# A change to a kernel

A Trainium2 kernel in raw Bass. Each change is traced through the code before it is run; then its result is given, and at the end why.

## The inputs

From the reference program:

~~~python
D_MODEL = 1024
BATCH = 1
SEQ = 1024
DEPTH = 2
CHUNK = 64
N_META = 16
HEAD_DIM = 64
N_GROUPS = 4
GROUP_W = D_MODEL // N_GROUPS
MIX_W = N_GROUPS * GROUP_W
CONV_K = 3
SWA_HEADS = GROUP_W // HEAD_DIM
SWA_KV_HEADS = SWA_HEADS // 2
SWA_GQA = SWA_HEADS // SWA_KV_HEADS
SWA_WINDOW = 128
SWA_WIN_CHUNKS = SWA_WINDOW // CHUNK
ROPE_THETA = 500000.0
ROPE_DIMS = HEAD_DIM // 4
RET_HEADS = GROUP_W // HEAD_DIM
RET_THETA = 10000.0
RET_EPS = 1e-6
RWKV_HEADS = GROUP_W // HEAD_DIM
DECAY_LORA = 32
A_LORA = 32
V_LORA = 32
G_LORA = 64
RWKV_GN_EPS = 64e-5
D_FF = 256 * round(8 * D_MODEL / 3 / 256)
LN_EPS = 1e-5
ALPHA = (2 * DEPTH) ** 0.25
BETA = (8 * DEPTH) ** -0.25
CONV_P = 3 * GROUP_W
SWA_P = SWA_HEADS * HEAD_DIM + 2 * SWA_KV_HEADS * HEAD_DIM
RET_P = 4 * GROUP_W
RWKV_SIZES = (GROUP_W, GROUP_W, GROUP_W, DECAY_LORA, A_LORA, G_LORA)
RWKV_P = sum(RWKV_SIZES)
IN_SIZES = (CONV_P, SWA_P, RET_P, RWKV_P)
IN_P = sum(IN_SIZES)
~~~

The reference program's inputs, by name, type and shape:

~~~text
x: float32 [1, 1024, 1024]
meta_tokens: float32 [16, 1024]
ln_in_g: float32 [1024]
ln_in_b: float32 [1024]
w_in: float32 [2, 1024, 3200]
conv_w: float32 [2, 3, 256]
swa_sinks: float32 [2, 4]
rwkv_mu: float32 [2, 896]
rwkv_w0: float32 [2, 256]
rwkv_w_up: float32 [2, 32, 256]
rwkv_a0: float32 [2, 256]
rwkv_a_up: float32 [2, 32, 256]
rwkv_g_up: float32 [2, 64, 256]
rwkv_k_k: float32 [2, 256]
rwkv_k_a: float32 [2, 256]
rwkv_r_k: float32 [2, 4, 64]
rwkv_gn_w: float32 [2, 256]
rwkv_gn_b: float32 [2, 256]
rwkv_v0: float32 [1, 256]
rwkv_v_down: float32 [1, 256, 32]
rwkv_v_up: float32 [1, 32, 256]
w_out: float32 [2, 1024, 1024]
ln1_g: float32 [2, 1024]
ln1_b: float32 [2, 1024]
ffn_w_up: float32 [2, 1024, 5632]
ffn_conv_w: float32 [2, 3, 5632]
ffn_w_down: float32 [2, 2816, 1024]
ln2_g: float32 [2, 1024]
ln2_b: float32 [2, 1024]
~~~

## The kernel

This version passes the check below. Parts that the changes do not touch are left out, as marked.

~~~python
from contextlib import ExitStack
import concourse.bass as bass
import numpy as np
from concourse import mybir
F32 = mybir.dt.float32
ALU = mybir.AluOpType
ACT = mybir.ActivationFunctionType
AX = mybir.AxisListType
DEPTH, D, META, SEQ = 2, 1024, 16, 1024
TOK = META + SEQ
P = 128
KD = D // P
D_FF = 2816
KF = D_FF // P
HD = 64
ALPHA = (2 * DEPTH) ** 0.25
LN_EPS, RET_EPS, GN_EPS = 1e-5, 1e-6, 64e-5
DECAY_SCALE = float(np.exp(-0.5))
TILES = [(0, META)] + [(META + P * j, P) for j in range(SEQ // P)]
NT = len(TILES)
GROUPS = 3
PER_GROUP = NT // GROUPS
CHUNKS = [(0, 348), (348, 348), (696, 344)]
NCH = len(CHUNKS)
SLOTS = 3
NEG = -1e30
IN_TILES = ["r0", "r1", "k0", "k1", "v0", "v1", "lo", "cc0", "cx0", "cb0", "cc1", "cx1", "cb1",
            "rq0", "rq1", "rk0", "rk1", "rv0", "rv1", "rg0", "rg1", "sq0", "sq1", "sk", "sv"]
FEATURES = IN_TILES[:13] + ["lw0", "lw1", "la0", "la1", "lg0", "lg1", "lt", "lv0", "lv1",
                            "ss0", "bo0", "ss1", "bo1"] \
    + IN_TILES[13:21] + ["pq0", "pq1", "pk0", "pk1"] + IN_TILES[21:25] + ["tq0", "tq1", "tk"]
FI = {name: i for i, name in enumerate(FEATURES)}
NF = len(FEATURES)
NUP = 2 * KF
N_IN = len(IN_TILES)
UNIQUE = N_IN + KD + NUP + KF
USES = list(range(N_IN)) + [N_IN + k for _ in range(GROUPS) for k in range(KD)] \
    + [N_IN + KD + m for m in range(NUP)] + [N_IN + KD + NUP + k for _ in range(GROUPS) for k in range(KF)]
NUSE = len(USES)
assert NUSE % SLOTS == 0 and NT % GROUPS == 0
USE_OUT, USE_UP, USE_DOWN = N_IN, N_IN + GROUPS * KD, N_IN + GROUPS * KD + NUP
VECTOR_STEPS = 242
LEVELS = 5
LEVELS_OF = [3] + [LEVELS] * (NT - 1)
LEVEL_BASE = [sum(LEVELS_OF[j % 2:j:2]) for j in range(NT)]
NLEV_OF = [sum(LEVELS_OF[b::2]) for b in range(2)]
RWKV_LAG = 9
CHAIN = 2 * (NT - 1)
C_SIZES = dict(ident=128, ones=128, permS=128, permR=128, maskML=256, lvl=LEVELS * 128, m2=128, m2T=128,
               i64=64, reset=TOK, alphaI=128, dmask=512, qdec=256, kdec=256, kdecM=256, glen=4, swmask=192,
               eps=3, one=1)
C_AT = {}
for _n, _s in C_SIZES.items():
    C_AT[_n] = sum(C_SIZES[m] for m in C_AT)
NC_COLS = sum(C_SIZES.values())
P_SIZES = dict(mu=7, w0=2, a0=2, v0=2, k_k=2, k_a=2, r_k=2, gn_w=2, gn_b=2, conv=6, ffn=3 * NUP, sink=4,
               up=256, vdown=64, vup=256)
P_AT = {}
for _n, _s in P_SIZES.items():
    P_AT[_n] = sum(P_SIZES[m] for m in P_AT)
NP_COLS = sum(P_SIZES.values())
ROWS, RW = 18, TOK + 2
MIXER_END = KD * TOK
STAGE = 6400
def staggered(tile_program, count, lag):
    live = []
    started = rounds = 0
    while live or started < count:
        if started < count and rounds == started * lag:
            live.append(tile_program(started))
            started += 1
        live = [prog for prog in live if next(prog, "ended") != "ended"]
        rounds += 1
def build(nc, x, meta, weights, params, lnp, consts, tables, out, stop=99):
    with ExitStack() as ctx:
        def sb(name, cols):
            return ctx.enter_context(nc.sbuf_tensor(name, [P, cols], F32))
        def sem(name):
            return ctx.enter_context(nc.semaphore(name))
# ... lines 80 to 86 left out
        mixT = pool_[:, 0:MIXER_END].rearrange("p (k t) -> p k t", k=KD)
        rows = pool_[:, MIXER_END:MIXER_END + ROWS * RW].rearrange("p (k t) -> p k t", k=ROWS)
# ... lines 89 to 93 left out
        def flat_rows(r, n):
            return pool_[:, MIXER_END + r * RW:MIXER_END + r * RW + n]
        def c(name, n=None):
            a = C_AT[name]
            return con[:, a:a + (n or C_SIZES[name])]
        def pc(name, i=0):
            a = P_AT[name] + i
            return par[:, a:a + 1]
        def row(r, a=0, n=TOK):
            return rows[:, r, 2 + a:2 + a + n]
        ident = c("ident")
        psum = ctx.enter_context(nc.psum_tensor("psum", [P, 8, 512], F32))
        def bank(b):
            return psum[:, b, :]
        at = [0]
        def small_cols(n):
            at[0] += n
            return small[:, at[0] - n:at[0]]
# ... lines 112 to 118 left out
        mx, nm, rsum, es, den, rden = (small_cols(4) for _ in range(6))
        sk4 = small_cols(4)
        def st(a, n):
            return stage[:, a:a + n]
        def rwkv_set(buf):
            return dict(
                BK=buf[:, 0:512].rearrange("p (t m k) -> p t m k", t=2, m=2),
                Vt=buf[:, 512:768],
                X=buf[:, 768:1280].rearrange("p (h k) -> p h k", h=4),
                S1=buf[:, 1280:2304].rearrange("p (h m s) -> p h m s", h=4, m=2),
                S2=buf[:, 2304:3328].rearrange("p (h m s) -> p h m s", h=4, m=2),
                TT=buf[:, 3328:4352].rearrange("p (h m s) -> p h m s", h=4, m=2),
                Y1=buf[:, 4352:4864].rearrange("p (h s) -> p h s", h=4),
                AU=buf[:, 4864:5376].rearrange("p (h s) -> p h s", h=4),
                GT=buf[:, 5376:5632].rearrange("p (c t k) -> p c t k", c=2, t=2),
                Fs=buf[:, 5632:5888].rearrange("p (c t k) -> p c t k", c=2, t=2),
                ET=buf[:, 5888:6144].rearrange("p (t s) -> p t s", t=2))
        rw = [rwkv_set(st(0, 6144)), rwkv_set(pool_[:, 2 * TOK:2 * TOK + 6144])]
        Zb = st(6144, 256).rearrange("p (b t k) -> p b t k", b=2, t=2)
        rKt, rVt = st(0, 256), st(256, 256)
        rSM = st(512, 512).rearrange("p (h s) -> p h s", h=4)
        rS = st(1024, 128).rearrange("p (t k) -> p t k", t=2)
        Vs = st(0, NT * P).rearrange("p (j k) -> p j k", j=NT)
        SC = st(1152, 1024).rearrange("p (h s) -> p h s", h=4)
        PR = st(2176, 1024).rearrange("p (h s) -> p h s", h=4)
        PT = st(3200, 1024).rearrange("p (m h s) -> p m h s", m=2, h=4)
        Os = st(4224, 256)
# ... lines 146 to 149 left out
        N = dict(
# ... lines 151 to 161 left out
            a_rope=3, a_init=1, a_vt=NCH, a_vtc=NCH, a_sc=NT, a_scm=NT, a_max=NT, a_exp=NT, a_es=NT, a_rden=NT,
# ... lines 163 to 168 left out
        S = {name: sem(name) for name in N}
# ... lines 170 to 173 left out
        def apart(eng, value):
            eng.compute_val(value)
            eng.wait_ge(s_in, 48)
            return value
        def slot_read(i, eng, L):
            if i < USE_OUT:
                eng.wait_ge(S["feat_mm"], L * N["feat_mm"] + NCH * (FI[IN_TILES[i]] + 1))
            elif USE_UP <= i < USE_DOWN:
                eng.wait_ge(S["up_mm"], L * N["up_mm"] + NCH * (i - USE_UP + 1))
            else:
                ph, i0, K = (0, USE_OUT, KD) if i < USE_UP else (1, USE_DOWN, KF)
                gi, k = divmod(i - i0, K)
                if k == K - 1:
                    eng.wait_ge(S["tok_mm"], L * N["tok_mm"] + ph * NT + (gi + 1) * PER_GROUP)
                else:
                    eng.wait_ge(S["tok_k"], L * N["tok_k"] + ph * GROUPS * (KD - 1) + gi * (K - 1) + k + 1)
# ... lines 190 to 278 left out
        def _(a):
# ... lines 280 to 288 left out
            with a.Fori(0, DEPTH) as L:
                def evac(name, r, func=ACT.Copy, bias=None, parts=P, dst=None):
                    for ch, (t0, n) in enumerate(CHUNKS):
                        a.wait_ge(S["feat_mm"], L * N["feat_mm"] + FI[name] * NCH + ch + 1)
                        d = row(r, t0, n) if dst is None else dst[:, t0:t0 + n]
                        kw = {} if bias is None else dict(bias=bias[:parts])
                        act(d[:parts], psum[:parts, ch, :n], func, **kw).then_inc(S["feat_ready"], 1)
                def heads_out(j, n, *banks):
                    for hh, b in enumerate(banks):
                        ins = act(Ybuf[:n, j * 256:(j + 1) * 256].rearrange("p (t h k) -> p t h k", t=2, h=2)[:, :, hh],
                                  b[:n, 0:128].rearrange("p (t k) -> p t k", t=2), ACT.Copy)
                    return ins
# ... lines 301 to 397 left out
                for j, (t0, n) in enumerate(TILES):
                    a.wait_ge(S["r_tr"], L * N["r_tr"] + j + 1)
                    act(rVt[:n], bank(4)[:n, 0:256], ACT.Copy).then_inc(S["r_vc"], 1)
                    a.wait_ge(S["r_o"], L * N["r_o"] + j + 1)
                    heads_out(j, n, bank(7), bank(4)).then_inc(S["r_oc"], 1)
                a.wait_ge(S["r_oc"], L * N["r_oc"] + NT)
                act(flat_rows(0, NT * 256), Ybuf, ACT.Square).then_inc(S["r_sq"], 1)
                a.wait_ge(S["r_ssq"], L * N["r_ssq"] + 1)
                act(s2, s1, ACT.Sqrt, bias=eps_ret, scale=1.0 / HD).then_inc(S["r_sd"], 1)
                if stop <= 3:
                    return
# ... lines 409 to 415 left out
                for b in range(NCH):
                    js = range(4 * b, min(4 * b + 4, NT))
                    a.wait_ge(S["a_vt"], L * N["a_vt"] + b + 1)
                    for j in js:
                        n = TILES[j][1]
                        ins = act(Vs[:n, j, :], bank(3 + b)[:n, (j % 4) * P:(j % 4 + 1) * P], ACT.Copy)
                    ins.then_inc(S["a_vtc"], 1)
                for j, (t0, n) in enumerate(TILES):
                    a.wait_ge(S["a_max"], L * N["a_max"] + j + 1)
                    for h in range(4):
                        ins = act(PR[:n, h, :], SC[:n, h, :], ACT.Exp, bias=nm[:n, h:h + 1],
                                  accum_out=rsum[:n, h:h + 1])
                    ins.then_inc(S["a_exp"], 1)
                    act(es[:n], sk4[:n], ACT.Exp).then_inc(S["a_es"], 1)
                    a.wait_ge(S["a_pt"], L * N["a_pt"] + j + 1)
                    for m in range(2):
                        ins = act(PT[:, m, :, :n], bank(5 + m).rearrange("p (h s) -> p h s", h=4)[:, :, :n], ACT.Copy)
                    ins.then_inc(S["a_ptc"], 1)
                    a.wait_ge(S["a_oT"], L * N["a_oT"] + j + 1)
                    act(mixT[:, 2:4, t0:t0 + n],
                                      bank(7)[:, 256:512].rearrange("p (t s) -> p t s", t=2)[:, :, :n], ACT.Copy).then_inc(S["a_mix"], 1)
                if stop <= 4:
                    return
                def ln_part(ph, q):
                    t0, n = TILES[q]
                    i = ph * NT + q
                    a.wait_ge(S["ln_mv"], L * N["ln_mv"] + i + 1)
                    act(sd[:n], mv[:n, 1:2], ACT.Sqrt, bias=eps_ln[:n]).then_inc(S["ln_sd"], 1)
                    a.wait_ge(S["ln_T"], L * N["ln_T"] + i + 1)
                    for b in range(2):
                        ins = act(hT[:, 4 * b:4 * b + 4, t0:t0 + n],
                                  bank(6 + b).rearrange("p (k t) -> p k t", k=4)[:, :, :n], ACT.Copy)
                    ins.then_inc(S["ln_hT"], 1)
# ... lines 449 to 468 left out
        def _(pe):
# ... lines 470 to 480 left out
            with pe.Fori(0, DEPTH) as L:
# ... lines 482 to 484 left out
                def at(value, few=False):
                    return apart(pe, value) if narrow[0] or few else value
                def next_slot():
                    i = use[0]
                    use[0] += 1
                    pe.wait_ge(S[f"slot{i % SLOTS}_loaded"], L * N[f"slot{i % SLOTS}_loaded"] + 16 * (i // SLOTS + 1))
                    return slots[:, i % SLOTS, :]
                def chunk_free(f, ready):
                    if f >= NCH:
                        pe.wait_ge(S[ready], L * N[ready] + f - NCH + 1)
                def feature(name, pairs, parts=P):
                    for ch, (t0, n) in enumerate(CHUNKS):
                        chunk_free(FI[name] * NCH + ch, "feat_ready")
                        for k, (lhsT, rhs) in enumerate(pairs):
                            ins = mm(psum[:parts, ch, :n], lhsT, rhs[:, t0:t0 + n], start=k == 0,
                                     stop=k == len(pairs) - 1)
                        ins.then_inc(S["feat_mm"], 1)
                    return ins
                def projection_in(name):
                    w = next_slot()
                    for ch, (t0, n) in enumerate(CHUNKS):
                        chunk_free(FI[name] * NCH + ch, "feat_ready")
                        for k in range(KD):
                            ins = mm(psum[:, ch, :n], w[:, k * P:(k + 1) * P], hT[:, k, t0:t0 + n],
                                     start=k == 0, stop=k == KD - 1)
                        ins.then_inc(S["feat_mm"], 1)
# ... lines 511 to 532 left out
                def transpose(dst, src, n):
                    return pe.transpose(dst, src, ident[:n, :n])
# ... lines 535 to 551 left out
                    def scores(lhs_row, b, hh):
                        pb = 64 * hh
                        for ct in range(2):
                            dst = bank(b).rearrange("p (t m s) -> p t m s", t=2, m=2)[:n, ct, :, :n]
                            ins = mm(dst, rows[pb:pb + 64, lhs_row + ct, 2 + t0:2 + t0 + n],
                                     rows[pb:pb + 64, ct:ct + 8:7, 2 + t0:2 + t0 + n], start=True, stop=True)
                        return ins
# ... lines 559 to 626 left out
                    def y_out(h):
                        return bank(b0 + 2 + h % 2)[:, 256 * (h % 2) + h // 2 * HD:256 * (h % 2) + (h // 2 + 1) * HD]
# ... lines 629 to 675 left out
                for j, (t0, n) in enumerate(TILES):
                    narrow[0] = j == 0
                    if j:
                        pe.wait_ge(S["r_state"], at(L * N["r_state"] + j))
                        pe.wait_ge(S["r_oc"], at(L * N["r_oc"] + j))
                    for ct in range(2):
                        transpose(bank(3)[:n, ct * P:(ct + 1) * P], row(2 + ct, t0, n), P)
                        ins = transpose(bank(4)[:n, ct * P:(ct + 1) * P], row(4 + ct, t0, n), P)
                    ins.then_inc(S["r_tr"], 1)
                    if j:
                        pe.wait_ge(S["r_sm"], at(L * N["r_sm"] + j))
                    for h in range(4):
                        ct, pb = h // 2, 64 * (h % 2)
                        ins = mm(bank(5 + h % 2)[:n, ct * P:ct * P + n], rows[pb:pb + 64, 2 + ct, 2 + t0:2 + t0 + n],
                                 rows[pb:pb + 64, ct, 2 + t0:2 + t0 + n], start=True, stop=True)
                    ins.then_inc(S["r_sc"], 1)
                    pe.wait_ge(S["r_kc"], at(L * N["r_kc"] + j + 1))
                    pe.wait_ge(S["r_vc"], at(L * N["r_vc"] + j + 1))
                    pe.wait_ge(S["r_sm"], at(L * N["r_sm"] + j + 1))
                    for h in range(4):
                        ct, pb = h // 2, 64 * (h % 2)
                        o = bank(7 - 3 * (h % 2))[:n, ct * HD:(ct + 1) * HD]
                        ins = mm(o, rSM[:n, h, :n], rVt[:n, h * HD:(h + 1) * HD], start=True, stop=j == 0)
                        if j:
                            ins = mm(o,
                                     rows[pb:pb + 64, 12 + ct, 2 + t0:2 + t0 + n], rS[pb:pb + 64, ct, :],
                                     start=False, stop=True)
                    ins.then_inc(S["r_o"], 1)
                    for h in range(4):
                        ct, pb = h // 2, 64 * (h % 2)
                        ins = mm(bank(3)[pb:pb + 64, ct * HD:(ct + 1) * HD], rKt[:n, h * HD:(h + 1) * HD],
                                 rVt[:n, h * HD:(h + 1) * HD], start=True, stop=True)
                    ins.then_inc(S["r_kv"], 1)
                narrow[0] = True
# ... lines 710 to 724 left out
                for b in range(NCH):
                    for j in range(4 * b, min(4 * b + 4, NT)):
                        t0, n = TILES[j]
                        ins = transpose(bank(3 + b)[:n, (j % 4) * P:(j % 4 + 1) * P], row(3, t0, n), P)
                    ins.then_inc(S["a_vt"], 1)
                narrow[0] = True
                pe.wait_ge(S["a_rope"], at(L * N["a_rope"] + 3))
                pe.wait_ge(S["a_vtc"], at(L * N["a_vtc"] + NCH))
                for j, (t0, n) in enumerate(TILES):
                    narrow[0] = j == 0
                    if j:
                        pe.wait_ge(S["a_scm"], at(L * N["a_scm"] + j))
                    for h in range(4):
# ... lines 738 to 740 left out
                        dst = bank(3 + h // 2)[:n]
# ... lines 742 to 745 left out
                        if j > 1:
                            ins = mm(dst[:, o + 64:o + 256], q, rows[kv:kv + 64, 2, 2 + t0 - 64:2 + t0 + P],
                                     start=True, stop=True)
                    ins.then_inc(S["a_sc"], 1)
                    pe.wait_ge(S["a_exp"], at(L * N["a_exp"] + j + 1))
                    if j:
                        pe.wait_ge(S["a_ptc"], at(L * N["a_ptc"] + j))
                    for m in range(2):
                        for h in range(4):
                            ins = transpose(bank(5 + m)[:, h * P:h * P + n], PR[:n, h, m * P:(m + 1) * P], n)
                    ins.then_inc(S["a_pt"], 1)
                    pe.wait_ge(S["a_ptc"], at(L * N["a_ptc"] + j + 1))
                    if j:
                        pe.wait_ge(S["a_mix"], at(L * N["a_mix"] + j))
                    for h in range(4):
                        kv = 64 * (h // 2)
                        dst = bank(7)[:n, h * HD:(h + 1) * HD]
                        ins = mm(dst, PT[:META, 0, h, :n], Vs[:META, 0, kv:kv + 64], start=True, stop=j == 0)
                        if j > 1:
                            mm(dst, PT[64:128, 0, h, :n], Vs[64:128, j - 1, kv:kv + 64], start=False, stop=False)
                        if j:
                            ins = mm(dst, PT[:, 1, h, :n], Vs[:, j, kv:kv + 64], start=False, stop=True)
                    ins.then_inc(S["a_o"], 1)
                    pe.wait_ge(S["a_on"], at(L * N["a_on"] + j + 1))
                    for ct in range(2):
                        ins = transpose(bank(7)[:, 256 + ct * P:256 + ct * P + n], Os[:n, ct * P:(ct + 1) * P], n)
                    ins.then_inc(S["a_oT"], 1)
                if stop <= 4:
                    return
                def ln_transposes(ph, q):
                    t0, n = TILES[q]
                    narrow[0] = q == 0
                    i = ph * NT + q
                    pe.wait_ge(S["ln_b"], at(L * N["ln_b"] + i + 1))
                    if i:
                        pe.wait_ge(S["ln_hT"], at(L * N["ln_hT"] + i))
                    for k in range(KD):
                        ins = transpose(psum[:, 6 + k // 4, (k % 4) * P:(k % 4) * P + n],
                                        lnx[:n, q % 2, k * P:(k + 1) * P], n)
                    ins.then_inc(S["ln_T"], 1)
                    narrow[0] = False
# ... lines 787 to 830 left out
        def _(v):
# ... lines 832 to 850 left out
            with v.Fori(0, DEPTH) as L:
                v.wait_ge(S["layer_open"], L * N["layer_open"] + 1)
                steps = [0]
                def step(ins):
                    steps[0] += 1
                    return steps[0]
# ... lines 857 to 913 left out
                    step(v.tensor_copy(PCp[:, ct, 1:2], m7[:, META - 1:META]).then_inc(S["vec"], 1))
                    step(v.tensor_copy(PCp[:, ct, 2:18], m7[:, META + 63::64]).then_inc(S["vec"], 1))
# ... lines 916 to 995 left out
                def b36(t):
                    return t[:, :, None].broadcast_to([P, 36, HD])
                v.wait_ge(S["w_yc"], L * N["w_yc"] + NT)
                k = step(v.tensor_reduce(s1, Y3, AX.X, ALU.add).then_inc(S["vec"], 1))
# ... lines 1000 to 1028 left out
                for ct in range(2):
                    step(tt(row(12 + ct, 0, META), row(ct, 0, META), qd[:, ct, 0:META], ALU.mult).then_inc(S["vec"], 1))
                    tt(row(12 + ct)[:, META:].rearrange("p (c s) -> p c s", s=P),
                                    row(ct)[:, META:].rearrange("p (c s) -> p c s", s=P),
                                    qd[:, ct, None, :].broadcast_to([P, NT - 1, P]), ALU.mult).then_inc(S["r_qd"], 1)
                k = step(v.memset(Ybuf[:, 0:256], 0.0).then_inc(S["vec"], 1))
                v.wait_ge(S["vec"], L * N["vec"] + k)
                dm = c("dmask").rearrange("p (h s) -> p h s", h=4)
                for j, (t0, n) in enumerate(TILES):
                    v.wait_ge(S["r_tr"], L * N["r_tr"] + j + 1)
                    tt(rKt[:n], bank(3)[:n, 0:256], c("kdec" if j else "kdecM")[:n], ALU.mult).then_inc(S["r_kc"], 1)
                    v.wait_ge(S["r_sc"], L * N["r_sc"] + j + 1)
                    for hh in range(2):
                        ins = tt(rSM[:n, hh::2, :n],
                                 bank(5 + hh)[:, 0:256].rearrange("p (t s) -> p t s", t=2)[:n, :, :n],
                                 dm[:n, hh::2, :n], ALU.mult)
                    ins.then_inc(S["r_sm"], 1)
                    v.wait_ge(S["r_kv"], L * N["r_kv"] + j + 1)
                    kv = bank(3)[:, 0:128].rearrange("p (t k) -> p t k", t=2)
                    if j == 0:
                        v.tensor_copy(rS, kv).then_inc(S["r_state"], 1)
                    else:
                        v.wait_ge(S["r_state"], L * N["r_state"] + j)
                        for ct in range(2):
                            ins = stt(rS[:, ct], rS[:, ct], con[:, C_AT["glen"] + ct:C_AT["glen"] + ct + 1],
                                      kv[:, ct], ALU.mult, ALU.add)
                        ins.then_inc(S["r_state"], 1)
                v.wait_ge(S["r_sq"], L * N["r_sq"] + 1)
                v.tensor_reduce(s1, flat_rows(0, NT * 256).rearrange("p (g k) -> p g k", k=HD),
                                              AX.X, ALU.add).then_inc(S["r_ssq"], 1)
                v.wait_ge(S["r_sd"], L * N["r_sd"] + 1)
                k = step(v.reciprocal(s3, s2).then_inc(S["vec"], 1))
                v.wait_ge(S["vec"], L * N["vec"] + k)
                tt(Y3, Y3, b36(s3), ALU.mult).then_inc(S["r_norm"], 1)
                for j, (t0, n) in enumerate(TILES):
                    v.wait_ge(S["r_oT"], L * N["r_oT"] + j + 1)
                    tt(mixT[:, 4:6, t0:t0 + n],
                                     bank(3 + j % 2)[:, 0:256].rearrange("p (t s) -> p t s", t=2)[:, :, :n],
                                     rows[:, 6:8, 2 + t0:2 + t0 + n], ALU.mult).then_inc(S["r_mix"], 1)
                if stop <= 3:
                    return
                v.wait_ge(S["tab_loaded"], L * N["tab_loaded"] + 64)
                v.memset(SC, NEG).then_inc(S["a_init"], 1)
                for i, name in enumerate(["tq0", "tq1", "tk"]):
                    v.wait_ge(S["feat_ready"], L * N["feat_ready"] + NCH * (FI[name] + 1))
                    p_ = row(4 + i % 2)
                    k = step(tt(row(i), row(i), row(6), ALU.mult).then_inc(S["vec"], 1))
                    k = step(tt(p_, p_, row(7), ALU.mult).then_inc(S["vec"], 1))
                    v.wait_ge(S["vec"], L * N["vec"] + k)
                    tt(row(i), row(i), p_, ALU.add).then_inc(S["a_rope"], 1)
                v.wait_ge(S["a_init"], L * N["a_init"] + 1)
                for j, (t0, n) in enumerate(TILES):
                    v.wait_ge(S["a_sc"], L * N["a_sc"] + j + 1)
                    if j:
                        v.wait_ge(S["a_exp"], L * N["a_exp"] + j)
                        v.wait_ge(S["a_es"], L * N["a_es"] + j)
                    ps = psum[:n, 3:5, :].rearrange("p b (h s) -> p (b h) s", h=2)
                    ins = ts(SC[:n, :, 0:META], ps[:, :, 0:META], HD ** -0.5, None, ALU.mult)
                    if j:
                        o = 128 if j == 1 else 64
                        w = 256 - o
                        for h in range(4):
                            ins = stt(SC[:n, h, o:], ps[:, h, o:], HD ** -0.5, c("swmask")[:n, 192 - w:],
                                      ALU.mult, ALU.add)
                    ins.then_inc(S["a_scm"], 1)
                    v.wait_ge(S["a_scm"], L * N["a_scm"] + j + 1)
                    k = step(v.tensor_reduce(mx[:n], SC[:n], AX.X, ALU.max).then_inc(S["vec"], 1))
                    v.wait_ge(S["vec"], L * N["vec"] + k)
                    sink = par[:n, P_AT["sink"]:P_AT["sink"] + 4]
                    k = step(tt(mx[:n], mx[:n], sink, ALU.max).then_inc(S["vec"], 1))
                    v.wait_ge(S["vec"], L * N["vec"] + k)
                    k = step(ts(nm[:n], mx[:n], -1.0, None, ALU.mult).then_inc(S["vec"], 1))
                    v.wait_ge(S["vec"], L * N["vec"] + k)
                    tt(sk4[:n], sink, nm[:n], ALU.add).then_inc(S["a_max"], 1)
                    v.wait_ge(S["a_exp"], L * N["a_exp"] + j + 1)
                    v.wait_ge(S["a_es"], L * N["a_es"] + j + 1)
                    k = step(tt(den[:n], rsum[:n], es[:n], ALU.add).then_inc(S["vec"], 1))
                    v.wait_ge(S["vec"], L * N["vec"] + k)
                    v.reciprocal(rden[:n], den[:n]).then_inc(S["a_rden"], 1)
                    v.wait_ge(S["a_rden"], L * N["a_rden"] + j + 1)
                    v.wait_ge(S["a_o"], L * N["a_o"] + j + 1)
                    if j:
                        v.wait_ge(S["a_oT"], L * N["a_oT"] + j)
                    tt(Os[:n].rearrange("p (h k) -> p h k", h=4),
                                    bank(7)[:n, 0:256].rearrange("p (h k) -> p h k", h=4),
                                    rden[:n, :, None].broadcast_to([n, 4, HD]), ALU.mult).then_inc(S["a_on"], 1)
                if stop <= 4:
                    return
                v.wait_ge(S["a_mix"], L * N["a_mix"] + NT)
                v.memset(rows[:, 14:ROWS, 0:2], 0.0).then_inc(S["pads"], 1)
                def layer_norm(ph, q):
                    t0, n = TILES[q]
# ... lines 1121 to 1167 left out
def constants():
    con = np.zeros((P, NC_COLS), np.float64)
    def put(name, a):
        a = np.asarray(a, np.float64).reshape(a.shape[0], -1)
        con[:a.shape[0], C_AT[name]:C_AT[name] + a.shape[1]] = a
# ... lines 1173 to 1212 left out
    put("eps", np.tile([LN_EPS, RET_EPS, GN_EPS], (P, 1)))
    put("one", np.ones((P, 1)))
    pos = np.arange(TOK, dtype=np.float32)
    def rope(dim, theta):
        inv = (1.0 / (np.float32(theta) ** (np.arange(0, dim, 2, dtype=np.float32) / np.float32(dim)))).astype(np.float32)
        ang = (pos[None, :] * inv[:, None]).astype(np.float32).astype(np.float64)
        return np.cos(ang), np.sin(ang)
# ... lines 1220 to 1227 left out
def lay_out(i):
    a = {k: np.asarray(v) for k, v in i.items()}
    G = 256
# ... lines 1231 to 1235 left out
        tag, ct = (name, 0) if name in ("lo", "sk", "sv") else (name[:-1], int(name[-1]))
# ... lines 1237 to 1246 left out
    def put(name, v):
        p[:, :v.shape[1], P_AT[name]:P_AT[name] + v.shape[2]] = v
    def cols(v):
        return v.reshape(DEPTH, -1, P).transpose(0, 2, 1)
# ... lines 1251 to 1267 left out
def kernel(**inputs):
    import concourse.bacc as bacc
    from concourse.bass_utils import run_bass_kernel_spmd
    nc = bacc.Bacc("TRN2", target_bir_lowering=False, num_devices=1)
    arrays = {f"in_{k}": np.ascontiguousarray(v) for k, v in lay_out(inputs).items()}
    args = [nc.dram_tensor(k, v.shape, F32, kind="ExternalInput").ap() for k, v in arrays.items()]
    out = nc.dram_tensor("out_0", (1, SEQ, D), F32, kind="ExternalOutput").ap()
    build(nc, *args, out)
    r = run_bass_kernel_spmd(nc, [arrays], core_ids=[0])
    return r.results[0]["out_0"]
~~~

## The check

Each version is built for the chip and then run in the instruction-level simulator with its race detector on. The run must end, and the outputs must be finite and agree with the reference within bounds. A version can fail by a data race, a semaphore race, a deadlock, NaN or inf, wrong values, a read of memory that it has not written, or a refusal by the build. The simulator fills memory that was never written with NaN and refuses most reads of bytes that still belong to an earlier tile. The race detector takes semaphore waits and drains, with what follows from them, as order. Queue order serves between TensorE's matmuls and transposes, except in the row-tile case below; on another engine it does not order a compute instruction's write after an earlier compute instruction's read, whatever the distance. It also counts as data races, when nothing orders them, two engines on one PSUM bank and 32-partition quadrant, reads included; two matmuls from different row tiles of one tiling mode into one bank and quadrant; and two Pool instructions in which different Q7 cores both read or both write the same 16 partitions, the cores being counted from each operand's start partition. A wait on an engine's compute instruction covers its earlier compute instructions. Most reads of SBUF or PSUM bytes last written under another tensor's name are refused, padding included.

## Change 1, to the kernel above

~~~diff
--- before.py
+++ after.py
@@ -62,12 +62,12 @@
 ROWS, RW = 18, TOK + 2
 MIXER_END = KD * TOK
 STAGE = 6400
-def staggered(tile_program, count, lag):
+def staggered(tile_program, count, lag, newer_first=False):
     live = []
     started = rounds = 0
     while live or started < count:
         if started < count and rounds == started * lag:
-            live.append(tile_program(started))
+            live.insert(0 if newer_first else len(live), tile_program(started))
             started += 1
         live = [prog for prog in live if next(prog, "ended") != "ended"]
         rounds += 1
@@ -116,8 +116,7 @@
         rstd = small_cols(1)
         PCp = small_cols(36).rearrange("p (t c) -> p t c", t=2)
         s1, s2, s3 = small_cols(36), small_cols(36), small_cols(36)
-        mx, nm, rsum, es, den, rden = (small_cols(4) for _ in range(6))
-        sk4 = small_cols(4)
+        mx3, nm3, rsum3, es3, den3, rden3, sk43 = ([small_cols(4) for _ in range(3)] for _ in range(7))
         def st(a, n):
             return stage[:, a:a + n]
         def rwkv_set(buf):
@@ -135,14 +134,16 @@
                 ET=buf[:, 5888:6144].rearrange("p (t s) -> p t s", t=2))
         rw = [rwkv_set(st(0, 6144)), rwkv_set(pool_[:, 2 * TOK:2 * TOK + 6144])]
         Zb = st(6144, 256).rearrange("p (b t k) -> p b t k", b=2, t=2)
-        rKt, rVt = st(0, 256), st(256, 256)
-        rSM = st(512, 512).rearrange("p (h s) -> p h s", h=4)
-        rS = st(1024, 128).rearrange("p (t k) -> p t k", t=2)
+        rKt = [st(1024 * b, 256) for b in range(2)]
+        rVt = [st(1024 * b + 256, 256) for b in range(2)]
+        rSM = [st(1024 * b + 512, 512).rearrange("p (h s) -> p h s", h=4) for b in range(2)]
+        rS = st(2048, 128).rearrange("p (t k) -> p t k", t=2)
         Vs = st(0, NT * P).rearrange("p (j k) -> p j k", j=NT)
-        SC = st(1152, 1024).rearrange("p (h s) -> p h s", h=4)
-        PR = st(2176, 1024).rearrange("p (h s) -> p h s", h=4)
-        PT = st(3200, 1024).rearrange("p (m h s) -> p m h s", m=2, h=4)
-        Os = st(4224, 256)
+        sets = [st(NT * P, 3072), flat_rows(8, 3072), flat_rows(11, 3072)]
+        SC = [t[:, 0:1024].rearrange("p (h s) -> p h s", h=4) for t in sets]
+        PR = [t[:, 1024:2048].rearrange("p (h s) -> p h s", h=4) for t in sets]
+        PT = [t[:, 2048:3072].rearrange("p (m h s) -> p m h s", m=2, h=4) for t in sets]
+        Os = [st(4224 + 256 * b, 256) for b in range(2)]
         lnx = st(0, 2048).rearrange("p (b d) -> p b d", b=2)
         lngb = st(2048, 2048).rearrange("p (b d) -> p b d", b=2)
         tmpG = st(4096, TOK)
@@ -159,7 +160,7 @@
             w_cent=1, w_sq=1, w_ssq=1, w_sd=1, w_norm=1, w_yT=NT, w_yTc=NT, w_mix=2,
             r_rope=4, r_qd=2, r_tr=NT, r_vc=NT, r_kc=NT, r_sc=NT, r_sm=NT, r_kv=NT, r_state=NT, r_o=NT, r_oc=NT,
             r_sq=1, r_ssq=1, r_sd=1, r_norm=1, r_oT=NT, r_mix=NT,
-            a_rope=3, a_init=1, a_vt=NCH, a_vtc=NCH, a_sc=NT, a_scm=NT, a_max=NT, a_exp=NT, a_es=NT, a_rden=NT,
+            a_rope=3, a_init=3, a_vt=NCH, a_vtc=NCH, a_sc=NT, a_scm=NT, a_max=NT, a_exp=NT, a_es=NT, a_rden=NT,
             a_pt=NT, a_ptc=NT, a_o=NT, a_on=NT, a_oT=NT, a_mix=NT,
             tok_mm=2 * NT, ln_mv=2 * NT, ln_sd=2 * NT, ln_x=2 * NT, ln_g=2 * NT, ln_b=2 * NT, ln_T=2 * NT,
             ln_hT=2 * NT, u_conv=KF, g_conv=KF, g_silu=KF, glu=KF, layer_open=1, out_done0=16 * ((NT - 1) // 2), out_done1=16 * (NT // 2),
@@ -395,11 +396,15 @@
                     if i >= 2:
                         a.wait_ge(S["r_rope"], L * N["r_rope"] + i - 1)
                     evac(name, 10 + i % 2)
-                for j, (t0, n) in enumerate(TILES):
+                def retention_tile(j):
+                    t0, n = TILES[j]
                     a.wait_ge(S["r_tr"], L * N["r_tr"] + j + 1)
-                    act(rVt[:n], bank(4)[:n, 0:256], ACT.Copy).then_inc(S["r_vc"], 1)
+                    act(rVt[j % 2][:n], bank(j % 3)[:n, 256:512], ACT.Copy).then_inc(S["r_vc"], 1)
+                    yield
                     a.wait_ge(S["r_o"], L * N["r_o"] + j + 1)
-                    heads_out(j, n, bank(7), bank(4)).then_inc(S["r_oc"], 1)
+                    b = 3 + 2 * (j % 2)
+                    heads_out(j, n, bank(b)[:, 256:], bank(b + 1)[:, 256:]).then_inc(S["r_oc"], 1)
+                staggered(retention_tile, NT, 1, newer_first=True)
                 a.wait_ge(S["r_oc"], L * N["r_oc"] + NT)
                 act(flat_rows(0, NT * 256), Ybuf, ACT.Square).then_inc(S["r_sq"], 1)
                 a.wait_ge(S["r_ssq"], L * N["r_ssq"] + 1)
@@ -420,20 +425,30 @@
                         n = TILES[j][1]
                         ins = act(Vs[:n, j, :], bank(3 + b)[:n, (j % 4) * P:(j % 4 + 1) * P], ACT.Copy)
                     ins.then_inc(S["a_vtc"], 1)
-                for j, (t0, n) in enumerate(TILES):
+                def attention_tile(j):
+                    t0, n = TILES[j]
+                    SC_, PR_, PT_, nm, rsum, es, sk4 = (t[j % 3] for t in (SC, PR, PT, nm3, rsum3, es3, sk43))
                     a.wait_ge(S["a_max"], L * N["a_max"] + j + 1)
+                    if j >= 3:
+                        a.wait_ge(S["a_pt"], L * N["a_pt"] + j - 2)
                     for h in range(4):
-                        ins = act(PR[:n, h, :], SC[:n, h, :], ACT.Exp, bias=nm[:n, h:h + 1],
+                        ins = act(PR_[:n, h, :], SC_[:n, h, :], ACT.Exp, bias=nm[:n, h:h + 1],
                                   accum_out=rsum[:n, h:h + 1])
                     ins.then_inc(S["a_exp"], 1)
                     act(es[:n], sk4[:n], ACT.Exp).then_inc(S["a_es"], 1)
+                    yield
                     a.wait_ge(S["a_pt"], L * N["a_pt"] + j + 1)
+                    if j >= 3:
+                        a.wait_ge(S["a_o"], L * N["a_o"] + j - 2)
                     for m in range(2):
-                        ins = act(PT[:, m, :, :n], bank(5 + m).rearrange("p (h s) -> p h s", h=4)[:, :, :n], ACT.Copy)
+                        ins = act(PT_[:, m, :, :n], bank(5 + m).rearrange("p (h s) -> p h s", h=4)[:, :, :n], ACT.Copy)
                     ins.then_inc(S["a_ptc"], 1)
+                    yield
+                    yield
                     a.wait_ge(S["a_oT"], L * N["a_oT"] + j + 1)
-                    act(mixT[:, 2:4, t0:t0 + n],
-                                      bank(7)[:, 256:512].rearrange("p (t s) -> p t s", t=2)[:, :, :n], ACT.Copy).then_inc(S["a_mix"], 1)
+                    act(mixT[:, 2:4, t0:t0 + n], bank(0)[:, 0:256].rearrange("p (t s) -> p t s", t=2)[:, :, :n],
+                        ACT.Copy).then_inc(S["a_mix"], 1)
+                staggered(attention_tile, NT, 1)
                 if stop <= 4:
                     return
                 def ln_part(ph, q):
@@ -673,39 +688,44 @@
                     feature(name, [(c("permR"), row(i))])
                 pe.wait_ge(S["r_rope"], at(L * N["r_rope"] + 4))
                 pe.wait_ge(S["r_qd"], at(L * N["r_qd"] + 2))
-                for j, (t0, n) in enumerate(TILES):
-                    narrow[0] = j == 0
-                    if j:
-                        pe.wait_ge(S["r_state"], at(L * N["r_state"] + j))
-                        pe.wait_ge(S["r_oc"], at(L * N["r_oc"] + j))
+                def retention_tile(j):
+                    t0, n = TILES[j]
+                    few = j == 0
+                    rKt_, rVt_, rSM_ = rKt[j % 2], rVt[j % 2], rSM[j % 2]
+                    kvb, scb = j % 3, 3 + 2 * (j % 2)
+                    if j >= 3:
+                        pe.wait_ge(S["r_state"], at(L * N["r_state"] + j - 2, few))
+                    if j >= 2:
+                        pe.wait_ge(S["r_oc"], at(L * N["r_oc"] + j - 1, few))
                     for ct in range(2):
-                        transpose(bank(3)[:n, ct * P:(ct + 1) * P], row(2 + ct, t0, n), P)
-                        ins = transpose(bank(4)[:n, ct * P:(ct + 1) * P], row(4 + ct, t0, n), P)
+                        transpose(bank(kvb)[:n, ct * P:(ct + 1) * P], row(2 + ct, t0, n), P)
+                        ins = transpose(bank(kvb)[:n, 256 + ct * P:256 + (ct + 1) * P], row(4 + ct, t0, n), P)
                     ins.then_inc(S["r_tr"], 1)
-                    if j:
-                        pe.wait_ge(S["r_sm"], at(L * N["r_sm"] + j))
                     for h in range(4):
                         ct, pb = h // 2, 64 * (h % 2)
-                        ins = mm(bank(5 + h % 2)[:n, ct * P:ct * P + n], rows[pb:pb + 64, 2 + ct, 2 + t0:2 + t0 + n],
+                        ins = mm(bank(scb + h % 2)[:n, ct * P:ct * P + n], rows[pb:pb + 64, 2 + ct, 2 + t0:2 + t0 + n],
                                  rows[pb:pb + 64, ct, 2 + t0:2 + t0 + n], start=True, stop=True)
                     ins.then_inc(S["r_sc"], 1)
-                    pe.wait_ge(S["r_kc"], at(L * N["r_kc"] + j + 1))
-                    pe.wait_ge(S["r_vc"], at(L * N["r_vc"] + j + 1))
-                    pe.wait_ge(S["r_sm"], at(L * N["r_sm"] + j + 1))
+                    yield
+                    pe.wait_ge(S["r_kc"], at(L * N["r_kc"] + j + 1, few))
+                    pe.wait_ge(S["r_vc"], at(L * N["r_vc"] + j + 1, few))
+                    pe.wait_ge(S["r_sm"], at(L * N["r_sm"] + j + 1, few))
+                    if j:
+                        pe.wait_ge(S["r_state"], at(L * N["r_state"] + j, few))
                     for h in range(4):
                         ct, pb = h // 2, 64 * (h % 2)
-                        o = bank(7 - 3 * (h % 2))[:n, ct * HD:(ct + 1) * HD]
-                        ins = mm(o, rSM[:n, h, :n], rVt[:n, h * HD:(h + 1) * HD], start=True, stop=j == 0)
+                        o = bank(scb + h % 2)[:n, 256 + ct * HD:256 + (ct + 1) * HD]
+                        ins = mm(o, rSM_[:n, h, :n], rVt_[:n, h * HD:(h + 1) * HD], start=True, stop=j == 0)
                         if j:
-                            ins = mm(o,
-                                     rows[pb:pb + 64, 12 + ct, 2 + t0:2 + t0 + n], rS[pb:pb + 64, ct, :],
+                            ins = mm(o, rows[pb:pb + 64, 12 + ct, 2 + t0:2 + t0 + n], rS[pb:pb + 64, ct, :],
                                      start=False, stop=True)
                     ins.then_inc(S["r_o"], 1)
                     for h in range(4):
                         ct, pb = h // 2, 64 * (h % 2)
-                        ins = mm(bank(3)[pb:pb + 64, ct * HD:(ct + 1) * HD], rKt[:n, h * HD:(h + 1) * HD],
-                                 rVt[:n, h * HD:(h + 1) * HD], start=True, stop=True)
+                        ins = mm(bank(kvb)[pb:pb + 64, ct * HD:(ct + 1) * HD], rKt_[:n, h * HD:(h + 1) * HD],
+                                 rVt_[:n, h * HD:(h + 1) * HD], start=True, stop=True)
                     ins.then_inc(S["r_kv"], 1)
+                staggered(retention_tile, NT, 1, newer_first=True)
                 narrow[0] = True
                 pe.wait_ge(S["r_norm"], at(L * N["r_norm"] + 1))
                 for j, (t0, n) in enumerate(TILES):
@@ -730,15 +750,18 @@
                 narrow[0] = True
                 pe.wait_ge(S["a_rope"], at(L * N["a_rope"] + 3))
                 pe.wait_ge(S["a_vtc"], at(L * N["a_vtc"] + NCH))
-                for j, (t0, n) in enumerate(TILES):
-                    narrow[0] = j == 0
-                    if j:
-                        pe.wait_ge(S["a_scm"], at(L * N["a_scm"] + j))
+                narrow[0] = False
+                def attention_tile(j):
+                    t0, n = TILES[j]
+                    few = j == 0
+                    PR_, PT_, Os_ = PR[j % 3], PT[j % 3], Os[j % 2]
+                    if j >= 2:
+                        pe.wait_ge(S["a_scm"], at(L * N["a_scm"] + j - 1, few))
                     for h in range(4):
                         kv = 64 * (h // 2)
                         q = rows[kv:kv + 64, h % 2, 2 + t0:2 + t0 + n]
                         o = (h % 2) * 256
-                        dst = bank(3 + h // 2)[:n]
+                        dst = bank(1 + 2 * (j % 2) + h // 2)[:n]
                         ins = mm(dst[:, o:o + META], q, rows[kv:kv + 64, 2, 2:2 + META], start=True, stop=True)
                         if j == 1:
                             ins = mm(dst[:, o + 128:o + 256], q, rows[kv:kv + 64, 2, 2 + t0:2 + t0 + P],
@@ -747,29 +770,35 @@
                             ins = mm(dst[:, o + 64:o + 256], q, rows[kv:kv + 64, 2, 2 + t0 - 64:2 + t0 + P],
                                      start=True, stop=True)
                     ins.then_inc(S["a_sc"], 1)
-                    pe.wait_ge(S["a_exp"], at(L * N["a_exp"] + j + 1))
+                    yield
+                    pe.wait_ge(S["a_exp"], at(L * N["a_exp"] + j + 1, few))
                     if j:
-                        pe.wait_ge(S["a_ptc"], at(L * N["a_ptc"] + j))
+                        pe.wait_ge(S["a_ptc"], at(L * N["a_ptc"] + j, few))
                     for m in range(2):
                         for h in range(4):
-                            ins = transpose(bank(5 + m)[:, h * P:h * P + n], PR[:n, h, m * P:(m + 1) * P], n)
+                            ins = transpose(bank(5 + m)[:, h * P:h * P + n], PR_[:n, h, m * P:(m + 1) * P], n)
                     ins.then_inc(S["a_pt"], 1)
-                    pe.wait_ge(S["a_ptc"], at(L * N["a_ptc"] + j + 1))
+                    yield
+                    pe.wait_ge(S["a_ptc"], at(L * N["a_ptc"] + j + 1, few))
                     if j:
-                        pe.wait_ge(S["a_mix"], at(L * N["a_mix"] + j))
+                        pe.wait_ge(S["a_on"], at(L * N["a_on"] + j, few))
                     for h in range(4):
                         kv = 64 * (h // 2)
                         dst = bank(7)[:n, h * HD:(h + 1) * HD]
-                        ins = mm(dst, PT[:META, 0, h, :n], Vs[:META, 0, kv:kv + 64], start=True, stop=j == 0)
+                        ins = mm(dst, PT_[:META, 0, h, :n], Vs[:META, 0, kv:kv + 64], start=True, stop=j == 0)
                         if j > 1:
-                            mm(dst, PT[64:128, 0, h, :n], Vs[64:128, j - 1, kv:kv + 64], start=False, stop=False)
+                            mm(dst, PT_[64:128, 0, h, :n], Vs[64:128, j - 1, kv:kv + 64], start=False, stop=False)
                         if j:
-                            ins = mm(dst, PT[:, 1, h, :n], Vs[:, j, kv:kv + 64], start=False, stop=True)
+                            ins = mm(dst, PT_[:, 1, h, :n], Vs[:, j, kv:kv + 64], start=False, stop=True)
                     ins.then_inc(S["a_o"], 1)
-                    pe.wait_ge(S["a_on"], at(L * N["a_on"] + j + 1))
+                    yield
+                    pe.wait_ge(S["a_on"], at(L * N["a_on"] + j + 1, few))
+                    if j:
+                        pe.wait_ge(S["a_mix"], at(L * N["a_mix"] + j, few))
                     for ct in range(2):
-                        ins = transpose(bank(7)[:, 256 + ct * P:256 + ct * P + n], Os[:n, ct * P:(ct + 1) * P], n)
+                        ins = transpose(bank(0)[:, ct * P:ct * P + n], Os_[:n, ct * P:(ct + 1) * P], n)
                     ins.then_inc(S["a_oT"], 1)
+                staggered(attention_tile, NT, 1)
                 if stop <= 4:
                     return
                 def ln_transposes(ph, q):
@@ -1034,17 +1063,21 @@
                 k = step(v.memset(Ybuf[:, 0:256], 0.0).then_inc(S["vec"], 1))
                 v.wait_ge(S["vec"], L * N["vec"] + k)
                 dm = c("dmask").rearrange("p (h s) -> p h s", h=4)
-                for j, (t0, n) in enumerate(TILES):
+                def retention_tile(j):
+                    t0, n = TILES[j]
+                    kvb, scb = j % 3, 3 + 2 * (j % 2)
                     v.wait_ge(S["r_tr"], L * N["r_tr"] + j + 1)
-                    tt(rKt[:n], bank(3)[:n, 0:256], c("kdec" if j else "kdecM")[:n], ALU.mult).then_inc(S["r_kc"], 1)
+                    tt(rKt[j % 2][:n], bank(kvb)[:n, 0:256], c("kdec" if j else "kdecM")[:n],
+                       ALU.mult).then_inc(S["r_kc"], 1)
                     v.wait_ge(S["r_sc"], L * N["r_sc"] + j + 1)
                     for hh in range(2):
-                        ins = tt(rSM[:n, hh::2, :n],
-                                 bank(5 + hh)[:, 0:256].rearrange("p (t s) -> p t s", t=2)[:n, :, :n],
+                        ins = tt(rSM[j % 2][:n, hh::2, :n],
+                                 bank(scb + hh)[:, 0:256].rearrange("p (t s) -> p t s", t=2)[:n, :, :n],
                                  dm[:n, hh::2, :n], ALU.mult)
                     ins.then_inc(S["r_sm"], 1)
+                    yield
                     v.wait_ge(S["r_kv"], L * N["r_kv"] + j + 1)
-                    kv = bank(3)[:, 0:128].rearrange("p (t k) -> p t k", t=2)
+                    kv = bank(kvb)[:, 0:128].rearrange("p (t k) -> p t k", t=2)
                     if j == 0:
                         v.tensor_copy(rS, kv).then_inc(S["r_state"], 1)
                     else:
@@ -1053,6 +1086,7 @@
                             ins = stt(rS[:, ct], rS[:, ct], con[:, C_AT["glen"] + ct:C_AT["glen"] + ct + 1],
                                       kv[:, ct], ALU.mult, ALU.add)
                         ins.then_inc(S["r_state"], 1)
+                staggered(retention_tile, NT, 1, newer_first=True)
                 v.wait_ge(S["r_sq"], L * N["r_sq"] + 1)
                 v.tensor_reduce(s1, flat_rows(0, NT * 256).rearrange("p (g k) -> p g k", k=HD),
                                               AX.X, ALU.add).then_inc(S["r_ssq"], 1)
@@ -1068,7 +1102,8 @@
                 if stop <= 3:
                     return
                 v.wait_ge(S["tab_loaded"], L * N["tab_loaded"] + 64)
-                v.memset(SC, NEG).then_inc(S["a_init"], 1)
+                for b in range(3):
+                    v.memset(SC[b], NEG).then_inc(S["a_init"], 1)
                 for i, name in enumerate(["tq0", "tq1", "tk"]):
                     v.wait_ge(S["feat_ready"], L * N["feat_ready"] + NCH * (FI[name] + 1))
                     p_ = row(4 + i % 2)
@@ -1076,23 +1111,26 @@
                     k = step(tt(p_, p_, row(7), ALU.mult).then_inc(S["vec"], 1))
                     v.wait_ge(S["vec"], L * N["vec"] + k)
                     tt(row(i), row(i), p_, ALU.add).then_inc(S["a_rope"], 1)
-                v.wait_ge(S["a_init"], L * N["a_init"] + 1)
-                for j, (t0, n) in enumerate(TILES):
+                v.wait_ge(S["a_init"], L * N["a_init"] + 3)
+                def attention_tile(j):
+                    t0, n = TILES[j]
+                    SC_, mx, nm, rsum, es, den, rden, sk4 = (
+                        t[j % 3] for t in (SC, mx3, nm3, rsum3, es3, den3, rden3, sk43))
+                    b = 1 + 2 * (j % 2)
                     v.wait_ge(S["a_sc"], L * N["a_sc"] + j + 1)
-                    if j:
-                        v.wait_ge(S["a_exp"], L * N["a_exp"] + j)
-                        v.wait_ge(S["a_es"], L * N["a_es"] + j)
-                    ps = psum[:n, 3:5, :].rearrange("p b (h s) -> p (b h) s", h=2)
-                    ins = ts(SC[:n, :, 0:META], ps[:, :, 0:META], HD ** -0.5, None, ALU.mult)
+                    if j >= 3:
+                        v.wait_ge(S["a_exp"], L * N["a_exp"] + j - 2)
+                        v.wait_ge(S["a_es"], L * N["a_es"] + j - 2)
+                    ps = psum[:n, b:b + 2, :].rearrange("p b (h s) -> p (b h) s", h=2)
+                    ins = ts(SC_[:n, :, 0:META], ps[:, :, 0:META], HD ** -0.5, None, ALU.mult)
                     if j:
                         o = 128 if j == 1 else 64
                         w = 256 - o
-                        for h in range(4):
-                            ins = stt(SC[:n, h, o:], ps[:, h, o:], HD ** -0.5, c("swmask")[:n, 192 - w:],
-                                      ALU.mult, ALU.add)
+                        ins = stt(SC_[:n, :, o:], ps[:, :, o:], HD ** -0.5,
+                                  c("swmask")[:n, None, 192 - w:].broadcast_to([n, 4, w]), ALU.mult, ALU.add)
                     ins.then_inc(S["a_scm"], 1)
                     v.wait_ge(S["a_scm"], L * N["a_scm"] + j + 1)
-                    k = step(v.tensor_reduce(mx[:n], SC[:n], AX.X, ALU.max).then_inc(S["vec"], 1))
+                    k = step(v.tensor_reduce(mx[:n], SC_[:n], AX.X, ALU.max).then_inc(S["vec"], 1))
                     v.wait_ge(S["vec"], L * N["vec"] + k)
                     sink = par[:n, P_AT["sink"]:P_AT["sink"] + 4]
                     k = step(tt(mx[:n], mx[:n], sink, ALU.max).then_inc(S["vec"], 1))
@@ -1100,6 +1138,8 @@
                     k = step(ts(nm[:n], mx[:n], -1.0, None, ALU.mult).then_inc(S["vec"], 1))
                     v.wait_ge(S["vec"], L * N["vec"] + k)
                     tt(sk4[:n], sink, nm[:n], ALU.add).then_inc(S["a_max"], 1)
+                    yield
+                    yield
                     v.wait_ge(S["a_exp"], L * N["a_exp"] + j + 1)
                     v.wait_ge(S["a_es"], L * N["a_es"] + j + 1)
                     k = step(tt(den[:n], rsum[:n], es[:n], ALU.add).then_inc(S["vec"], 1))
@@ -1107,11 +1147,13 @@
                     v.reciprocal(rden[:n], den[:n]).then_inc(S["a_rden"], 1)
                     v.wait_ge(S["a_rden"], L * N["a_rden"] + j + 1)
                     v.wait_ge(S["a_o"], L * N["a_o"] + j + 1)
-                    if j:
-                        v.wait_ge(S["a_oT"], L * N["a_oT"] + j)
-                    tt(Os[:n].rearrange("p (h k) -> p h k", h=4),
-                                    bank(7)[:n, 0:256].rearrange("p (h k) -> p h k", h=4),
-                                    rden[:n, :, None].broadcast_to([n, 4, HD]), ALU.mult).then_inc(S["a_on"], 1)
+                    if j >= 2:
+                        v.wait_ge(S["a_oT"], L * N["a_oT"] + j - 1)
+                    tt(Os[j % 2][:n].rearrange("p (h k) -> p h k", h=4),
+                       bank(7)[:n, 0:256].rearrange("p (h k) -> p h k", h=4),
+                       rden[:n, :, None].broadcast_to([n, 4, HD]), ALU.mult).then_inc(S["a_on"], 1)
+                    yield
+                staggered(attention_tile, NT, 1)
                 if stop <= 4:
                     return
                 v.wait_ge(S["a_mix"], L * N["a_mix"] + NT)
~~~

### Trace

Step 1. The hunks in order.
- `staggered`: gains `newer_first`, which inserts at the front of `live`.
- Small columns: seven 4-column names become three copies each, 28 to 84 columns.
- Stage views: rKt, rVt, rSM doubled (stage 0..2048), rS moved to 2048..2176. SC/PR/PT become three sets (stage 1152..4224, rows 8..10, rows 11..13). Os doubled (4224..4736).
- `a_init` count 1 to 3.
- Scalar retention: rVt now read from `bank(j % 3)[:n, 256:512]`, outputs from banks 3+2(j%2) and the next, columns 256 up.
- Scalar attention: staggered, with new a_pt and a_o waits; mix read from bank 0.
- PE retention: both transposes into bank j%3, scores and outputs into banks 3..6, two segments.
- PE attention: scores in banks 1..4, output transpose in bank 0, four segments.
- Vector retention and attention: the same splits, and one 3-D `stt` replaces four.

Step 2. Program order of `staggered` in retention, lag 1, newer first. Round 0: A0. Round 1: A1, B0. Round 2: A2, B1. Round 8: A8, B7. Round 9: B8. All three engines use this order.
Does it deadlock? PE A2 waits r_oc >= 1, which is scalar B0. That needs r_o 1 from PE B0, already issued in round 1. PE A3 waits r_state >= 1, vector B0, which needs r_kv 1 from PE B0. PE B8 waits r_state >= 8, vector B7, which needs PE B7. No cycle appears.

Step 3. Retention buffer reuse. Vector A2 rewrites rKt[0], last read by PE's kv matmuls in B0. Vector first waits `r_tr` 3, attached to PE A2, which is behind B0; a wait on it covers B0. rVt[0] has the same gate. rSM[0] is behind r_sc 3. Bank 0 returns at tile 3, after r_state >= 1, so tile 0's kv read is done. Banks 3 and 4 return at tile 2 after r_oc >= 1, and tile 0's score reads were waited for through r_sm in PE B0. These accesses are ordered.

Step 4. Who reads bank j%3 at the same time? For tile 0, PE writes
`transpose(bank(kvb)[:n, ct * P:(ct + 1) * P], row(2 + ct, t0, n), P)` and
`transpose(bank(kvb)[:n, 256 + ct * P:256 + (ct + 1) * P], row(4 + ct, t0, n), P)`, both in bank 0, then increments r_tr to 1.
Vector waits `S["r_tr"]` at 1 and reads `bank(kvb)[:n, 0:256]` into rKt[0], incrementing r_kc.
Scalar waits `S["r_tr"]` at 1 and reads `bank(j % 3)[:n, 256:512]` into rVt[0], incrementing r_vc.
Both reads are on partitions 0..15, quadrant 0 of bank 0. Is there an edge between them? Scalar does not wait for r_kc, and Vector does not wait for r_vc. PE waits for both, but only in B0, after both reads. The columns are disjoint, yet the Trainium skill's PSUM page says two engines on one bank and quadrant collide at any address in it, reads against reads included.

Step 5. Could another wait order them in some tile? For tile 1, PE fills bank 1 and raises r_tr to 2. Scalar A1 follows scalar A0, Vector A1 follows Vector A0; neither has seen the other's tile-1 read. For tile 4, bank 1 again: PE A4 waits r_state 2 and r_oc 3, which order older readers only. Tile 8, bank 2, quadrants 0..3: the same two waits, r_tr 9 on each side. The pair is unordered in all 9 tiles of both layers. In the old code the K transposes went to bank 3 and the V transposes to bank 4, so the same pair of waits kept the readers on separate banks. This is a race by the check's rule, whatever the instruction timing.

Step 6. Other retention banks. Vector's masked-score reads in bank 3/4 precede PE's output matmuls there through `r_sm`. Scalar reads the outputs after r_o. PE's kv matmuls in bank j%3 follow both r_kc and r_vc, and Vector reads them after r_kv. While tile j+1 starts, it uses the other pair and another kv bank. Before tile 0, r_rope 4 covers evacuation of pk1 from banks 0..2.

Step 7. Attention banks. Tile 0 scores go to banks 1 and 2 after a_rope 3, which follows feat_ready for tk, the last feature. Tile 2 reuses them after a_scm >= 1. Tile 1 uses banks 3 and 4 after a_vtc 3. Banks 5 and 6 are guarded by a_ptc, bank 7 by a_on j, bank 0 by a_mix j. Each bank has one reading engine at a time.

Step 8. Attention order, oldest first: PE round 3 is D0, C1, B2, A3. D0 waits a_on 1, from Vector's round 2, which needs a_o 1 from PE round 2. C1 waits a_ptc 2 from Scalar round 2. B2 waits a_exp 3 from Scalar round 2. A3 waits a_scm 2. Scalar round 3 exp of tile 3 waits a_pt 1. No cycle. Set reuse at tile 3: SC[0] after a_exp 1 and a_es 1, PR[0] after a_pt 1, PT[0] after a_o 1; Os[0] at tile 2 after a_oT 1.

Step 9. Bytes. Sets 1 and 2 take 3072 of 3126 columns in rows 8..10 and 11..13; attention's printed rows are 0..7. SC[0] now covers part of rKt[1] and all of rVt[1], rSM[1] and rS; Vector's memset follows the r_oT waits and a vec wait, which cover those readers and its own last rS write. Each of the three SC buffers is memset, so the columns no matmul fills hold NEG. The broadcast mask has shape [n, 4, w], w = 128 or 192, matching `ps[:, :, o:]`, with one PSUM input.

Step 10. The width of `small` is in left-out lines, so whether 56 more columns fit is not shown. token_gemm's wait before it takes bank 0 is partly left out as well. Neither supports a finding.

Step 11. Weighing. The certain fault is Vector's rKt read against Scalar's rVt read on bank j%3, first met in retention tile 0 of layer 0, well before attention. No semaphore orders it on any schedule. The other uncertainties are unseen. Forecast: the race detector reports a PSUM bank conflict.

Verdict before the run: it fails with a data race (chance of passing: 4 in 100).

### Result

The version failed with a data race.

~~~text
PsumBankConflict: PSUM bank conflict (core 0): Activation READ(psum) and the earlier DVE READ(psum) both use PSUM bank 0, partitions 0-31, and nothing orders them: the earlier instruction is DVE instruction #315 and engine Activation is only synchronized with DVE instructions through #313.
Prior Instruction I-10329 : DVE TensorTensor wait:S[r_tr]>=R[DVE_tmp_9795] out=[dt.float32@stage_set:[[6400, 16], [1, 256]]] in=[dt.float32@psum_set:[[4096, 16], [1, 256]], dt.float32@con_set+3920:[[4376, 16], [1, 256]]] op=AluOpType.mult  update:S[r_kc]++1
Current Instruction I-2329 : ACT Activation wait:S[r_tr]>=R[Activation_tmp_1772] out=[dt.float32@stage_set+256:[[6400, 16], [1, 256]]] in=[dt.float32@psum_set+256:[[4096, 16], [1, 256]], 0, 1, 0] func=ActivationFunctionType.Copy  update:S[r_vc]++1
~~~

## Trying a fix

Steps 4 and 5 found it: DVE #315 reads `psum_set` columns 0..255 into rKt, Activation reads +256 into rVt, both bank 0, partitions 0-31, both behind only `r_tr`. One `r_kc` wait on the Scalar side orders every tile.

~~~diff
--- before.py
+++ after.py
@@ -400,4 +400,5 @@
                     t0, n = TILES[j]
                     a.wait_ge(S["r_tr"], L * N["r_tr"] + j + 1)
+                    a.wait_ge(S["r_kc"], L * N["r_kc"] + j + 1)
                     act(rVt[j % 2][:n], bank(j % 3)[:n, 256:512], ACT.Copy).then_inc(S["r_vc"], 1)
                     yield
~~~

Scalar's read now follows Vector's in each tile, and PE's kv matmuls already wait for both. Vector raises `r_kc` j+1 after its segment of tile j-2, which needs only Scalar's first segment of tile j-2, so no cycle closes. No count or buffer changes. The build accepted the small columns, but attention never ran: its sets in rows 8..13 and its unprinted neighbours are the main risk. Chance of passing: 82 in 100.

The patched version passed the check.

The pass confirms that one `r_kc` wait orders the readers and that the staggered attention holds in the simulator; the patched version was not run on a chip. It cures the fault, giving up the K and V copies' overlap. Bank 7, idle in retention, could take V instead if PE also waited for `r_vc` j before tile j's V transposes, since it would be one bank for all tiles; this is untested. "needs only Scalar's first segment of tile j-2" is false: PE's `r_oc` waits also need Scalar's earlier second segments, through tile j-2 for `r_tr`.

## Why change 1 failed

The deciding rule is stated by the check and by the Trainium skill's PSUM page: one bank and 32-partition quadrant is one resource, disjoint columns and read against read included. Before the change K lay in bank 3 and V in bank 4, so the shared wait did no harm.

A chip can be harmed: the skill reports overlapping Scalar and Vector reads on trn2 raising `PSUM_COLLISION`, mostly with wrong data. Whether these short reads overlap in this kernel on a chip was not tested.

The trace in hindsight. Step 4 decided it, and step 5 carried it to all 9 tiles; the message shows only tile 0, the rest follows from the code. Steps 2, 3 and 6 to 9 are supported by the pass of the patched version, which keeps those lines, in the simulator only. Step 10 left the size of `small` and the start of token_gemm open because those lines are left out; the pass settles both for the check. No second fault showed.

To carry over. When a change packs two PSUM results that were in separate banks into one, list every engine that reads or writes either half in a shared 32-partition quadrant, and look for an order between every two of them. A shared wait on the producer gives none between two readers, and disjoint columns do not separate them.
